# A change to a kernel

A Trainium2 kernel in raw Bass. Each change is traced through the code before it is run; then its result is given, and at the end why.

## The inputs

From the reference program:

~~~python
D_MODEL = 1024
BATCH = 1
SEQ = 1024
DEPTH = 2
N_MIXERS = 3
POOL_WINDOWS = (2, 4, 8, 16)
POOL_GROUPS = len(POOL_WINDOWS)
POOL_GROUP_DIM = D_MODEL // POOL_GROUPS
SGU_CHUNK = 128
SGU_WIDTH = D_MODEL
SGU_HEAD_DIM = 128
SGU_HEADS = SGU_WIDTH // SGU_HEAD_DIM
MLA_HEADS = 16
MLA_Q_LORA = 256
MLA_KV_LORA = 128
MLA_NOPE = 128
MLA_ROPE = 64
MLA_V = 128
ROPE_THETA = 10000.0
Q_BLOCK = 128
D_FF = 4 * D_MODEL
RMS_EPS = 1e-6
LN_EPS = 1e-5
MAX_POS_OFFSET = 4096
N_POOL_LAYERS = len(range(0, DEPTH, N_MIXERS))
N_SGU_LAYERS = len(range(1, DEPTH, N_MIXERS))
N_MLA_LAYERS = len(range(2, DEPTH, N_MIXERS))
DEPTH_2 = 1
GRID_W = 64
HEAD_DIM = 64
D_MIX = D_MODEL
A_HEADS = 8
A_KV_HEADS = 2
B_HEADS = 8
A_WIDTH = A_HEADS * HEAD_DIM
A_KV_WIDTH = A_KV_HEADS * HEAD_DIM
B_WIDTH = B_HEADS * HEAD_DIM
SPLITS = (A_WIDTH, A_KV_WIDTH, A_KV_WIDTH, A_WIDTH, B_WIDTH, B_WIDTH, B_WIDTH, B_WIDTH)
D_IN = sum(SPLITS)
AXIS_DIM = HEAD_DIM // 2
ROPE_PAIRS = AXIS_DIM // 2
def setup_inputs(seed=0):
    out = dict(first_inputs(seed))
    for name, value in second_inputs(seed + 1).items():
        if name != "x":
            out[name + "_2"] = value
    return out
def setup_inputs(seed=0):
    import zlib
    import numpy as np
    out = dict(_drawn_inputs(seed))
    spreads = {}
    factors = {'sgu_ln_g': 4.222,
     'sgu_ln_b': 8.0,
     'sgu_b_s': 2.808,
     'norm_gain_2': 8.0,
     'q_norm_a_2': 8.0,
     'k_norm_a_2': 8.0,
     'na_rpb_2': 35.89,
     'final_norm_gain_2': 7.776}
    for name, (base, spread) in spreads.items():
        noise = np.random.default_rng([zlib.crc32(name.encode()), seed]).standard_normal(out[name].shape)
        drawn = base * np.exp(spread * noise) if base else spread * noise
        out[name] = __import__('jax').numpy.asarray(drawn.astype(out[name].dtype))
    for name, factor in factors.items():
        out[name] = (out[name] * factor).astype(out[name].dtype)
    return out
~~~

## The kernel

This version passes the check below. Parts that the changes do not touch are left out, as marked.

~~~python
import concourse.bass as bass
import numpy as np
from concourse import mybir
F32 = mybir.dt.float32
F32R = mybir.dt.float32r
ALU = mybir.AluOpType
ACT = mybir.ActivationFunctionType
AX_X = mybir.AxisListType.X
P = 128
S = 1024
D = 1024
KT = D // P
NH = 2
H = S // NH
F = 4 * D
UC = 256
UNIT = KT * UC
# ... lines 18 to 21 left out
A_BANKS, D_BANKS = 2, 4
# ... lines 23 to 40 left out
NPASS = len(PASSES)
# ... lines 42 to 44 left out
PRODUCTS = (("S1", "T1", "D", True), ("A11", "B11", "A", True), ("S2", "T2", "B", True), ("S3", "T3", "C", True),
# ... lines 46 to 69 left out
STEPS = ("spatial_load start opening prepare ahead split weights_lo ada mods norm pool up down values normalise_v spatial gates mix "
         "resplit spill project rotation heads v_a silu plain vals attend_start attend attend_end split_x last_unit last "
         "c_again combine first_up first_tile first_sums fetch ops fast fetched_ada loads passes finish").split()
class Tally:
# ... lines 74 to 93 left out
    def loop(self, eng, count, per, body):
        start = dict(self.n)
        with eng.Fori(0, count) as i:
# ... lines 97 to 99 left out
        for name in self.n:
            assert name == "uc" or self.n[name] == start[name] + per.get(name, 0), name
            self.n[name] = start[name] + count * per.get(name, 0)
# ... lines 103 to 177 left out
def reach(eng, sem, count):
    if not isinstance(count, int) or count > 0:
        eng.wait_ge(sem, count)
def build(nc, x_in, cols_in, const_in, c_in, ada_w, ada_t, pool_w, sgu_in, sgu_ws, sgu_bs, sgu_out, w1, w2,
# ... lines 182 to 201 left out
    both = sb("both", [P, 4])
# ... lines 203 to 212 left out
    Whi = sb("Whi", [P, 2, UNIT], F32R)
# ... lines 214 to 302 left out
    PS_ALL = nc.alloc_psum_tensor("banks", [P, 8, H], F32)
    A, Dn, B6, B7 = PS_ALL[:, 0:2, :], PS_ALL[:, 2:6, :], PS_ALL[:, 6, :], PS_ALL[:, 7, :]
    SB_, TP, OB = PS_ALL[:, 0:4, :], PS_ALL[:, 4:6, :], PS_ALL[:, 6:8, :]
# ... lines 306 to 315 left out
    def normed_tile(which, n):
        return X[:, n % KT, half(n // KT)] if which in (1, 3) else NB[:, n % 4, :]
# ... lines 318 to 331 left out
    def operand_at(base, q, t=None):
        if q == 0 and t == NPASS - 1:
            q = 7
        slot, at = (base, q) if q < 4 else (1 - base, q - 4)
        return Whi[:, slot, at * H:(at + 1) * H], Wlo[:, slot, at * H:(at + 1) * H]
# ... lines 337 to 339 left out
        at = {(0, "S1"): 4 * UC, (0, "S2"): 5 * UC, (0, "S4"): 6 * UC, (1, "S1"): 6 * UC}.get((t, name))
# ... lines 341 to 356 left out
        s, at = (T.n["u"] + 2 + n % RAW // 4) % STAGES, n % 4 * H
# ... lines 358 to 369 left out
    def sq_tile(order, i):
        if order == "blocks":
# ... lines 372 to 387 left out
        at = 3 * KT + KH2 + k
# ... lines 389 to 393 left out
    def stats(hf, order="down"):
        if hf == 1 and order in ("pooled", "blocks"):
            return PS_ALL[:, 5 if order == "pooled" else 2, :]
        return (B6, A[:, 1, :])[hf]
    def pair_of(hf, v):
        return stats(hf, "blocks")[:, 0:8].rearrange("p (t v) -> p v t", v=2)[:, v, :]
    def tile(order, i):
        return (i // KT, i % KT) if order == "down" else (i % 4 // 2, 2 * (i // 4) + i % 2)
    def row_of(order, i):
        return 2 * OUT_ORDER[i // 4] + (0, 1, 1, 0)[i % 4] if order == "blocks" else tile(order, i)[1]
    def sums(order, hf):
        if order == "blocks":
# ... lines 406 to 409 left out
    def summed(order):
        return KT - 2 if order in ("pooled", "blocks") else KT - 1
# ... lines 412 to 421 left out
    def last_weights(c):
        if c < 2:
            slot = LAST_SLOT if c == 0 else 1 - LAST_SLOT
            return Whi[:, slot, :], Wlo[:, slot, :]
# ... lines 426 to 447 left out
    std_ready, both_ready, std1_ready = sem("std_ready"), sem("both_ready"), sem("std1_ready")
    x_rescaled = sem("x_rescaled")
    r1_own, r1_ready = sem("r1_own"), sem("r1_ready")
    rstd_own, rstd_ready = sem("rstd_own"), sem("rstd_ready")
# ... lines 452 to 536 left out
    def walk(eng, parts):
        do = {**dict.fromkeys(STEPS, nothing), **parts}
        T = Tally()
# ... lines 540 to 565 left out
        def norm(which, order="down"):
            do["norm"](T, which, order)
            count_norm(which == 4, order)
            T.add(b=16, h=16, g=1)
        def count_norm(dual=False, order="down"):
            T.add(q=2 * KT, s=0 if dual else adds(order, 2 * KT - 1),
                  st=2 * KT if dual else 6 if order in ("pooled", "blocks") else 4, n=2)
        do["start"](T)
        do["opening"](T)
        T.add(q=KT)
        do["pool"](T)
        T.add(u=21, ada=8, mod=4, w=2, c=1, b=16, g=1, d=16)
        T.n["un"] = T.n["u"]
        def mlp(l, after, then):
# ... lines 580 to 640 left out
            for t in range(NPASS):
                do["passes"](T, gate, l, t, base, then)
# ... lines 643 to 648 left out
        T.add(sp=1)
        norm(1, "pooled")
        mlp(0, src_values(0, 0), 2)
        do["spill"](T)
        T.add(sp=1)
        norm(2, "blocks")
# ... lines 655 to 672 left out
        T.add(c=4)
# ... lines 674 to 689 left out
        T.add(h=2 * KT)
        for j in range(4):
            step("project", src_in(sgu_out, j + 1) if j < 3 else src_in(w1[1], 0), dict(d=4),
                 j, mod[:, 1, 2 * KT:3 * KT], j == 0, 3)
        T.add(sp=1)
        norm(3, "project")
        mlp(1, src_in(w_in2, 0), 4)
        do["spill"](T)
        T.add(sp=1)
        norm(4, "blocks")
        ahead = [src_in(w_in2, c) for c in range(1, 13)] + [src_in(w_out2, c) for c in range(4)]
        for T.lead in range(2):
            do["ahead"](T, ahead[T.lead])
        T.lead = 2
# ... lines 704 to 708 left out
        T.add(c=-1)
        do["v_a"](T)
        T.add(a=2, c=1)
        step("silu", nxt(3), dict(a=4), 0)
        stores("vals", 0, P, P)
        T.add(d=8, o=8, ol=8)
# ... lines 715 to 742 left out
        T.add(x=2 * KT, d=16, h=2 * KT)
# ... lines 744 to 746 left out
    def load_head(eng, T, kind, i, e, what, ahead=0):
# ... lines 748 to 773 left out
    with block:
        @block.sync
        def _(sync):
# ... lines 777 to 907 left out
            def passes(T, gate, l, t, base, then):
# ... lines 909 to 938 left out
            def norm(T, which, order):
                if order == "blocks":
                    sync.wait_ge(stat_done, T("st", 2 * KT if which == 4 else 6))
# ... lines 942 to 950 left out
            def project(T, j, gate, first, then=None):
# ... lines 952 to 1040 left out
            walk(sync, dict(start=start, ahead=load, ada=lambda T, l, cc, q: load(T, src_ada(l, cc, q)),
                            split=load, opening=opening, pool=pool, spill=spill, fetch=fetch, first_tile=first_tile, fast=fast, passes=passes,
                            values=values, gates=gates,
                            split_x=split_x, project=project, norm=norm, spatial_load=spatial, c_again=c_again, rotation=rotation, finish=finish,
                            heads=heads, silu=silu, vals=vals, plain=plain, attend_start=attend_start, attend=attend))
        @block.gpsimd
        def _(pool):
# ... lines 1048 to 1059 left out
            def add_squares(T, order, i):
# ... lines 1061 to 1070 left out
                if order == "blocks" and k == 1:
# ... lines 1072 to 1090 left out
            def squares_of(T, j):
                for i in range(4 * j, 4 * j + 4):
                    add_squares(T, "pooled", i)
# ... lines 1094 to 1146 left out
            def passes(T, gate, l, t, base, then):
# ... lines 1148 to 1156 left out
                if then == 2:
                    for i in range(*{NPASS - 2: (0, 4), NPASS - 1: (4, 16)}.get(t, (0, 0))):
                        add_squares(T, "blocks", i)
            def project(T, j, gate, first, then=None):
                for i in range(4 * j, 4 * j + 4):
                    add_squares(T, "project", i)
# ... lines 1163 to 1242 left out
            walk(pool, dict(start=start, pool=pool_step, fast=fast, passes=passes,
                            spatial=spatial, project=project, heads=heads, attend=attend,
                            attend_end=attend_end, last=last))
        @block.scalar
        def _(act):
# ... lines 1248 to 1250 left out
            def split(T, src):
# ... lines 1252 to 1257 left out
                nc.scalar.activation(Whi[:, T.n["w"] % 2, :], stage[:, s, :], ACT.Copy).then_inc(w_hi, 1)
            def square(T, order, i, dual=False, flip=0):
                hf, k = tile(order, i)
                if order == "blocks":
# ... lines 1262 to 1268 left out
                else:
                    last_hf, last_k = tile(order, i - 2)
                    if last_k >= summed(order):
                        act.wait_ge(stat_done, T("st", 3 * last_hf + last_k - 4 if order == "pooled" else 2 * last_hf + 2))
# ... lines 1273 to 1275 left out
            def deviation(T, order, hf, dual=False):
                act.wait_ge(set_ready, 6)
                act.wait_ge(stat_done, T("st", complete(order, hf) if dual else (3 if order in ("pooled", "blocks") else 2) * (hf + 1)))
# ... lines 1279 to 1286 left out
            def norm_hi(T, which, n):
                hf, k = n // KT, n % KT
                shift = 0.0 if which == 4 else mod[:, which // 2, (which % 2) * 3 * KT + k:(which % 2) * 3 * KT + k + 1]
                act.wait_ge(tb_ready, T("b", n + 1))
                nc.scalar.activation(Hhi[:, k, half(hf)], normed_tile(which, n), ACT.Identity, bias=shift).then_inc(hi_done, 1)
            def completed(T, order, i, at, then):
                act.wait_ge(d_free, at)
                square(T, order, i, then == 4, 6 if then == 1 else 0)
            def opening(T):
                act.wait_ge(set_ready, 6)
                nc.scalar.activation(root[:], epsc[:, 0:1], ACT.Sqrt)
                for k in range(KT):
                    act.wait_ge(x_filled[k], 16)
                    nc.scalar.activation(XSQ[:, k, :], X[:, k, :], ACT.Square).then_inc(sq_done, 1)
                for hf in range(NH):
                    act.wait_ge(x_sum, hf + 1)
                    nc.scalar.activation(std1[:, hf, :], stats(hf)[:, 0:4], ACT.Sqrt, scale=1.0 / D,
                                         bias=epsc[:, 0:1]).then_inc(x_std, 1)
                act.wait_ge(c_row_in, 16)
                nc.scalar.activation(acc[:], acc[:], ACT.Silu).then_inc(c_ready, 1)
                nc.scalar.activation(root[:], epsc[:, 0:1], ACT.Sqrt)
                copy_row(0)
                copy_row(1)
            def copy_row(cc):
                act.wait_ge(row_ready, cc + 1)
                act.wait_ge(unit_done, 4 * cc + 4)
                for h in range(2):
                    nc.scalar.activation((rows[0:1, cc, half(h)] if cc < 2 else row2[0:1, 0, half(h)]),
                                         row_bank(cc, h), ACT.Copy).then_inc(row_copied, 1)
            def scaled(n):
                k = pooled_tile(n)
                act.wait_ge(po_ready, n + 1)
                nc.scalar.activation(PG[:, k, :], PO[:, k, :], ACT.Identity, scale=gain[:, 0, k:k + 1],
                                     bias=shift[:, k:k + 1]).then_inc(pooled_g, 1)
            def pool(T):
                act.wait_ge(gain_ready, 1)
                act.wait_ge(x_sum, NH)
                act.wait_ge(shift_ready, 1)
                for n in range(5):
                    scaled(n)
                copy_row(2)
                for n in range(5, KT):
                    scaled(n)
                squares_of(T, 0)
                squares_of(T, 1)
                act.wait_ge(stage_in[20 % STAGES], 16 * (20 // STAGES + 1))
                act.wait_ge(mod_done, 2)
                for h in range(2):
                    at = slice(h * UNIT // 2, (h + 1) * UNIT // 2)
                    nc.scalar.activation(Whi[:, 1, at], stage[:, 20 % STAGES, at], ACT.Copy).then_inc(w_hi, 1)
                squares_of(T, 2)
                squares_of(T, 3)
            def squares_of(T, j):
                for i in range(4 * j, 4 * j + 4):
                    completed(T, "pooled", i, i + 1, 1)
                    if i == 14:
                        deviation(T, "pooled", 0)
# ... lines 1344 to 1350 stand in the diff
                    norm_hi(T, which, n)
            def pass_hi(T, l, t, base, q):
                n = NPASS * l + t
                if q == 0:
                    act.wait_ge(pass_in[t % 2], 16 * (NPASS // 2 * l + t // 2 + 1))
                if PRODUCTS[q][0] in ("S1", "S3", "S2", "S4"):
                    act.wait_ge(ps_sums, 4 * n + ("S1", "S3", "S2", "S4").index(PRODUCTS[q][0]) + 1)
                nc.scalar.activation(pass_columns(t, operand_at(base, q, t)[0]), pass_source(T, t, q), ACT.Copy).then_inc(ps_hi, 1)
            def right_hi(T, l, p, q):
                n = len(SIDES) * p + q
                act.wait_ge(raw_in[n % RAW], 16 * (len(SIDES) * CHUNKS // RAW * l + n // RAW + 1))
                nc.scalar.activation(right_side(SIDES[q], p % KH2)[0], raw_tile(T, n), ACT.Copy).then_inc(raw_hi, 1)
            def passes(T, gate, l, t, base, then):
                o = PASSES[t][0]
                steps = right_steps(t)
                for q in order_of(t):
                    act.wait_ge(pass_done, done_by(l, t, q))
                    if q == 1 and t == FIRST_PASS[o]:
                        if t == 2:
                            act.wait_ge(t_stored["T3"], 16 * PAIRS * (l + 1))
                        nc.scalar.activation(UT[:, o, :], fast_bank("A", t), ACT.Copy).then_inc(u_begun, 1)
                    if t + 1 < NPASS:
                        pass_hi(T, l, t + 1, base, q)
                    if t == 0 and q == 0:
                        for p, r in right_steps(-1)[len(SIDES)]:
                            right_hi(T, l, p, r)
                    for p, r in steps[q]:
                        right_hi(T, l, p, r)
                    if t == NPASS - 1 and q == 3:
                        s = T.n["u"] % STAGES
                        act.wait_ge(stage_in[s], T.fill() * 16)
                        nc.scalar.activation(Whi[:, T.n["w"] % 2, :], stage[:, s, :], ACT.Copy).then_inc(w_hi, 1)
                    if t == NPASS - 1 and q == 0:
                        deviation(T, "blocks", 0, then == 4)
                    for i in SQUARED[then].get((t, q), ()):
                        block_square(T, l, i, then)
                for p, r in steps[len(SIDES)]:
                    right_hi(T, l, p, r)
                if t == NPASS - 1:
                    block_square(T, l, 15, then)
            def block_square(T, l, i, then):
                act.wait_ge(evicted, finished(l, i))
                square(T, "blocks", i, then == 4)
            def project(T, j, gate, first, then=None):
                if j == 0 and then is not None:
                    act.wait_ge(set_ready, 6)
                    nc.scalar.activation(root[:], epsc[:, 0:1], ACT.Sqrt)
                if then is not None:
                    for i in range(4):
                        completed(T, "project", 4 * j + i, T("d", i + 1), then)
# ... lines 1401 to 1640 left out
            walk(act, dict(start=start, prepare=prepare, v_a=v_a, split=split, opening=opening,
                           norm=norm, pool=pool, passes=passes, values=values, gates=gates,
                           combine=combine, first_tile=first_tile, ops=ops, fast=fast,
                           normalise_v=normalise_v, resplit=resplit, project=project, heads=heads,
                           split_x=split_x, last_unit=last_unit, last=last, vals=vals, silu=silu, plain=plain, attend=attend, attend_end=attend_end))
        @block.vector
        def _(dve):
# ... lines 1648 to 1675 left out
            def weights_lo(T, u, w, first, after):
# ... lines 1677 to 1679 left out
                ins = nc.vector.tensor_tensor(Wlo[:, w % 2, at], stage[:, u % STAGES, at],
                                              Whi[:, w % 2, at].bitcast(F32), ALU.subtract)
                if after == 2:
                    ins.then_inc(unit_done, 1)
            def make_gain(T, which):
                if which == 4:
# ... lines 1686 to 1691 left out
                l, sc = which // 2, (which % 2) * 3 * KT + KT
                dve.wait_ge(mod_done, T("mod"))
                nc.vector.scalar_tensor_tensor(out=gain[:, which, :], in0=mod[:, l, sc:sc + KT], scalar=1.0,
                                               in1=col(("mix_g", "mlp_g")[which % 2] + str(l)), op0=ALU.add,
                                               op1=ALU.mult).then_inc(gain_ready, 1)
            def invert(T, hf, dual=False):
                if dual:
                    dve.wait_ge(stat_done, T("st", complete("blocks", hf)))
                    reach(dve, std_ready, T("n", hf))
                    dve.wait_ge(std1_ready, hf + 1)
                    nc.vector.tensor_scalar(out=both[:], in0=pair_of(hf, 0), scalar1=EPS, scalar2=None,
                                            op0=ALU.mult).then_inc(dve_own, 1)
                    own[0] += 1
                    dve.wait_ge(dve_own, own[0])
                    nc.vector.tensor_tensor(both[:], both[:], pair_of(hf, 1), ALU.add) \
                        .then_inc(both_ready, 1)
                dve.wait_ge(std_ready, T("n", hf + 1))
                reach(dve, rstd_ready, T("n", hf))
                nc.vector.reciprocal(rstd[:], std[:]).then_inc(rstd_own, 1)
# ... lines 1711 to 1722 left out
            def normed(n):
                k = pooled_tile(n)
                for hf, bank in enumerate((B7, B6)):
# ... lines 1726 to 1728 left out
                    nc.vector.scalar_tensor_tensor(out=PH[:, n % 2, PAD + hf * H:PAD + (hf + 1) * H],
                                                   in0=X[:, k, half(hf)], scalar=0.5 if k < 2 else 1.0, in1=bank,
# ... lines 1731 to 1737 left out
            def pooled(n):
# ... lines 1739 to 1752 left out
            def first_mods(count, *columns):
                dve.wait_ge(ada_sum, count)
# ... lines 1755 to 1758 left out
            def pool(T):
                for n in range(6):
                    normed(n)
                    pooled(n)
# ... lines 1763 to 1783 left out
                    if q == 2:
                        T.add(mod=2)
                        mods(T, 0, 3)
                        T.add(mod=-2)
                        add_pooled(3)
                T.add(mod=3)
                dve.wait_ge(unit_done, 20)
                mods(T, 0, 4)
                T.add(u=-20, ada=-8, mod=-3)
            def add_pooled(j):
                for i in range(4 * j, 4 * j + 4):
                    hf, k = i % 4 // 2, KT - 2 - 2 * j + i % 2
                    dve.wait_ge(d_ready, i + 1)
                    nc.vector.scalar_tensor_tensor(out=X[:, k, half(hf)], in0=pooled_bank(i),
                                                   scalar=pg[:, k:k + 1], in1=X[:, k, half(hf)],
                                                   op0=ALU.mult, op1=ALU.add).then_inc(d_free, 1)
            def split_lo(T, i, out_lo, out_hi):
                dve.wait_ge(hi_done, T("h", i + 1))
                nc.vector.tensor_tensor(out_lo, TA[:, i % 2, :], out_hi.bitcast(F32),
                                        ALU.subtract).then_inc(lo_done, 1)
            def norm_scaled(T, which, n):
                hf, k = n // KT, n % KT
                if k == 0:
                    dve.wait_ge(rstd_ready, T("n", hf + 1))
                dve.wait_ge(gain_ready, T("g", 1))
                if which in (2, 4):
                    reach(dve, lo_done, T("h", n - 3))
                elif n == 0:
                    dve.wait_ge(x_stored, 16 * KT * T("sp"))
                nc.vector.scalar_tensor_tensor(out=normed_tile(which, n), in0=X[:, k, half(hf)],
                                               scalar=gain[:, which, k:k + 1], in1=(B7, Dn[:, 0, :])[hf],
                                               op0=ALU.mult, op1=ALU.mult).then_inc(tb_ready, 1)
            def norm_lo(T, which, n):
                hf, k = n // KT, n % KT
                shift = 0.0 if which == 4 else mod[:, which // 2, (which % 2) * 3 * KT + k:(which % 2) * 3 * KT + k + 1]
                dve.wait_ge(hi_done, T("h", n + 1))
                nc.vector.scalar_tensor_tensor(out=Hlo[:, k, half(hf)], in0=normed_tile(which, n), scalar=shift,
                                               in1=Hhi[:, k, half(hf)].bitcast(F32), op0=ALU.add,
                                               op1=ALU.subtract).then_inc(lo_done, 1)
            def norm(T, which, order):
                if which in (1, 3):
                    make_gain(T, which)
                    at = 3 * KT
                    nc.vector.tensor_tensor(shift_gap[:], mod[:, which // 2, at + KH2:at + KT], mod[:, which // 2, at:at + KH2],
                                            ALU.subtract).then_inc(gap_ready, 1)
                if order != "blocks":
                    invert(T, 0)
                if order == "pooled":
                    dve.wait_ge(w_hi, 2)
# ... lines 1833 to 1839 stand in the diff
                    if n >= 1:
                        norm_lo(T, which, n - 1)
            def right_sum(T, l, name, k):
                if name == "T1":
                    dve.wait_ge(lo_done, T("h"))
                    a, b = X[:, k, half(1)], X[:, k, half(0)]
                elif name == "T3":
                    dve.wait_ge(tb_ready, T("b", KH2 + k + 1 - KT))
                    dve.wait_ge(sums_lo, 16 * l + k + 1)
                    a, b = X[:, KH2 + k, half(1)], X[:, k, half(1)]
                elif name == "T2":
                    dve.wait_ge(sums_made, 16 * l + k + 1)
                    a, b = X[:, KH2 + k, half(1)], X[:, k, half(0)]
                else:
                    dve.wait_ge(sums_made, 16 * l + 2 * KH2 + k + 1)
                    a, b = X[:, KH2 + k, half(0)], X[:, KH2 + k, half(1)]
                nc.vector.tensor_tensor(sum_place(name, k), a, b, ALU.subtract).then_inc(sums_made, 1)
            def combine(T, l, name):
                for k in range(KH2 if name in SUMS else 0):
                    right_sum(T, l, name, k)
                for k in range(KH2 if name in SUMS else 0):
                    n = 16 * l + KH2 * SUMS.index(name) + k
                    hi, lo = right_side(name, k)
                    dve.wait_ge(sums_hi, n + 1)
                    if name == "T1" and k == 0:
                        dve.wait_ge(gap_ready, l + 1)
                    nc.vector.scalar_tensor_tensor(out=lo, in0=sum_place(name, k), scalar=sum_shift(l, name, k),
                                                   in1=hi.bitcast(F32), op0=ALU.add, op1=ALU.subtract).then_inc(sums_lo, 1)
            def operand_lo(T, g, base, q):
                hi, lo = operand_at(base, q)
                dve.wait_ge(op_hi, 7 * g + q + 1)
                nc.vector.tensor_tensor(columns_of(lo), operand_source(T.n["u"] % STAGES, q), columns_of(hi).bitcast(F32),
                                        ALU.subtract).then_inc(unit_done if q == 6 else op_lo, 1)
            def weight_sum(T, g, name, free):
                s = T.n["u"] % STAGES
                if name == "S1":
                    dve.wait_ge(stage_in[s], T.fill() * 16)
                    if free is not None:
                        dve.wait_ge(unit_done, free)
                    out, a, b, op = columns_of(S_sum[:]), raw_block(s, 1, 0), raw_block(s, 1, 1), ALU.add
                elif name == "S3":
                    out, a, b, op = raw_block(s, 1, 0), raw_block(s, 0, 0), raw_block(s, 1, 0), ALU.subtract
                elif name == "S2":
                    dve.wait_ge(w_sums, 4 * g + 1)
                    dve.wait_ge(op_lo, 6 * g + 1)
                    out, a, b, op = columns_of(S_sum[:]), columns_of(S_sum[:]), raw_block(s, 0, 0), ALU.subtract
                else:
                    dve.wait_ge(w_sums, 4 * g + 3)
                    dve.wait_ge(op_lo, 6 * g + 3)
# ... lines 1889 to 1901 left out
            def join(g, n, out, product, bank, other):
                dve.wait_ge(product_done, 7 * g + product + 1)
                nc.vector.tensor_tensor(out, fast_bank(bank, g), other, ALU.add).then_inc(joined, 1)
# ... lines 1905 to 1954 left out
                join(g, 1, U1[:], 3, "C", U2[:])
                dve.wait_ge(joined, 5 * g + 2)
                join(g, 2, m_full["22"][:], 0, "D", U1[:])
                after(3)
                after(4)
                if p == 0:
                    dve.wait_ge(f_sums, 8 * l + 3)
                    dve.wait_ge(f_stored[0][0], 16 * (2 * l + 2))
                join(g, 3, m_full["21"][:], 5, "C", U2[:])
                after(5)
                if p == 0:
                    dve.wait_ge(f_stored[0][1], 16 * (2 * l + 2))
                join(g, 4, m_full["12"][:], 6, "D", U2[:])
                after(6)
            def evict(l, t, gate, name):
                o, at = PASSES[t][0], {"D1": ("D", 0, "22"), "A1": ("A", 1, None), "B": ("B", 2, None), "C1": ("C", 3, "22"),
                                       "A2": ("A", 4, "11"), "C2": ("C", 5, "21"), "D2": ("D", 6, "12")}
                u = UT[:, o, :]
                if name in at:
                    bank, q, b = at[name]
                    dve.wait_ge(pass_done, done_by(l, t, q))
                    source = fast_bank(bank, t)
                else:
                    source, b = u, name[1:]
                if b is None:
                    if t == FIRST_PASS[o]:
                        dve.wait_ge(u_begun, OUTS * l + t + 1)
                    else:
                        dve.wait_ge(evicted, evicted_by(l, t, name) - 1)
                    nc.vector.tensor_tensor(u, source, u, ALU.add).then_inc(evicted, 1)
                    return
                x, k = out_tile(t, b)
                if t == FIRST_PASS[o] and b in ("22", "11"):
                    dve.wait_ge(x_filled[k], 16 * (l + 2))
                dve.wait_ge(evicted, evicted_by(l, t, name) - 1)
                nc.vector.scalar_tensor_tensor(out=x, in0=source, scalar=gate[:, k:k + 1], in1=x, op0=ALU.mult,
                                               op1=ALU.add).then_inc(evicted, 1)
            def passes(T, gate, l, t, base, then):
                steps = right_steps(t)
                if t == NPASS - 3:
                    make_gain(T, then)
                for q in order_of(t):
                    for of, name in evictions(t, q):
                        evict(l, of, gate, name)
                    if t + 1 < NPASS:
                        pass_lo(T, l, t + 1, base, q)
                    if t == 0 and q == 0:
                        for p, r in right_steps(-1)[len(SIDES)]:
# ... lines 2003 to 2014 stand in the diff
                for n, t in enumerate(tokens):
                    dve.wait_ge(a_free, T("a", n + 1))
                    nc.vector.bn_stats(bstat[:, t, c, :], V[:, t, half(c)]).then_inc(bs_own, 1)
            def offsets():
                dve.wait_ge(ws_loaded, 32)
                dve.wait_ge(row_sum, 1)
                for h in range(KT):
                    bank = (B6, B7)[h // 4]
                    nc.vector.scalar_tensor_tensor(out=bs[:, h, :], in0=bank[:, h % 4 * P:(h % 4 + 1) * P],
                                                   scalar=col("ln_b")[:, h:h + 1], in1=bs[:, h, :],
                                                   op0=ALU.mult, op1=ALU.add).then_inc(bs_ready, 1)
            def normalise_v(T):
                for i in range(KT):
                    dve.wait_ge(bs_own, KT + i + 1)
                    ins = nc.vector.bn_aggr(mv[:, i, :], bstat[:, i].rearrange("p b s -> p (b s)"))
                ins.then_inc(v_norm, 1)
                offsets()
                dve.wait_ge(v_std, 1)
                chained(nc.vector.reciprocal(vrs[:], vstd[:]))
                for i in range(KT):
                    ins = nc.vector.tensor_scalar(out=V[:, i, :], in0=V[:, i, :], scalar1=mv[:, i, 0:1],
                                                  scalar2=vrs[:, i:i + 1], op0=ALU.subtract, op1=ALU.mult)
                ins.then_inc(v_norm, 1)
            def prepare(T, j):
                for h in range(2):
                    dve.wait_ge(hi_done, T("h", 2 * h + 1))
                    nc.vector.tensor_tensor(WSlo[:, h, :], ws[:, 2 * j + h, :], WShi[:, h, :].bitcast(F32),
                                            ALU.subtract).then_inc(lo_done, 1)
                    dve.wait_ge(hi_done, T("h", 2 * h + 2))
                    nc.vector.tensor_tensor(Vlo[:, h], V[:, :, (2 * j + h) * P:(2 * j + h + 1) * P],
                                            Vhi[:, h].bitcast(F32), ALU.subtract).then_inc(lo_done, 1)
            def mix(T, j):
                for h in range(2):
                    head = 2 * j + h
                    for hf in range(NH):
                        i = 2 * h + hf
                        dve.wait_ge(d_ready, T("d", i + 1))
                        dve.wait_ge(a_free, T("a"))
                        dve.wait_ge(bs_ready, KT)
                        bank = Dn[:, i % D_BANKS, :]
                        chained(nc.vector.scalar_tensor_tensor(
                            out=bank.rearrange("p (n t) -> p n t", t=P), in0=bank.rearrange("p (n t) -> p n t", t=P),
                            scalar=col("ln_g")[:, head:head + 1],
                            in1=bs[:, head:head + 1, :].broadcast_to([P, 4, P]), op0=ALU.mult, op1=ALU.add))
                        nc.vector.tensor_tensor(X[:, head, half(hf)], bank, X[:, head, half(hf)],
                                                ALU.mult).then_inc(d_free, 1)
                        if j == 3 and i < 3:
                            for k in (2 * i, 2 * i + 1):
# ... lines 2063 to 2088 left out
            def last(T):
                for i in range(2 * KT):
# ... lines 2091 to 2102 left out
                    if i == 11:
                        invert(T, 0)
# ... lines 2105 to 2107 left out
                invert(T, 1)
                for n in range(KT, 2 * KT):
                    scaled(T, n)
            def scaled(T, n):
# ... lines 2112 to 2114 left out
                nc.vector.scalar_tensor_tensor(out=X[:, k, half(hf)], in0=X[:, k, half(hf)],
                                               scalar=col("final2")[:, k:k + 1], in1=(B7, Dn[:, 0, :])[hf],
                                               op0=ALU.mult, op1=ALU.mult).then_inc(x_scaled, 1)
            def project(T, j, gate, first, then=None):
# ... lines 2119 to 2156 left out
            def head_norm(r):
                if r >= 0:
# ... lines 2159 to 2163 left out
                    nc.vector.scalar_tensor_tensor(out=QN[:, r % 2, :], in0=copies[r % len(copies)][:], scalar=g,
                                                   in1=B6, op0=ALU.mult, op1=ALU.mult).then_inc(qn_done, 1)
            def head_rope(T, r, hf, i):
                if r >= 0:
                    dve.wait_ge(rot_ready, r + 1)
                    chained(nc.vector.tensor_tensor(RT[:, 1, :], B7, rope[:, 1, half(hf)], ALU.mult))
# ... lines 2170 to 2195 left out
            def row_maxima(T, u, kind, n):
# ... lines 2197 to 2200 left out
                else:
# ... lines 2202 to 2209 left out
                    bank = SB_[:, 2 * (u % 2):2 * (u % 2) + n // m, 0:m]
                    nc.vector.memset(top_score[:, u % 2:u % 2 + 1], 0.0)
                    nc.vector.tensor_tensor_reduce(out=scores, in0=bank, in1=bias[u // QT % 2][:, b0:b0 + n].rearrange("p (b n) -> p b n", n=m), scale=-1.0,
# ... lines 2213 to 2264 left out
            walk(dve, dict(start=start, prepare=prepare, ada=ada, fetched_ada=ada, mods=mods, weights_lo=weights_lo,
                           opening=opening, norm=norm, pool=pool, passes=passes, values=values,
                           combine=combine, ops=ops, fast=fast,
                           normalise_v=normalise_v, mix=mix, resplit=resplit, project=project,
# ... lines 2269 to 2272 left out
        def _(pe):
# ... lines 2274 to 2278 left out
            def weights(T, at):
                c = T.n["c"] % 2
                return Whi[:, c, at:at + P], Wlo[:, c, at:at + P]
# ... lines 2282 to 2297 left out
            def both_stats(T, i):
                hf, k = tile("blocks", i)
                pe.wait_ge(sq_done, T("q", i + 1))
                pe.wait_ge(g_sq_ready, 2)
                stat(T, hf, sq_tile("blocks", i), k == 0, k == KT - 1, g_sq[:, row_of("blocks", i), :], "blocks")
            def block_stats(T, hf):
                pe.wait_ge(sum_done, T("s", adds("blocks", 9 + 2 * hf)))
                stat(T, hf, sums("blocks", hf), True, False, order="blocks")
                for i in (12 + 2 * hf, 13 + 2 * hf):
                    pe.wait_ge(sq_done, T("q", i + 1))
                    stat(T, hf, sq_tile("blocks", i), False, i % 2 == 1, order="blocks")
            def spread(T, hf, bank):
                pe.wait_ge(rstd_own, T("n", hf + 1))
                if T.n["n"] == 0:
                    pe.wait_ge(const_loaded, 16)
                along_columns(bank).then_inc(rstd_ready, 1)
            def along_columns(bank, values=rstd):
                for t in range(4):
                    ins = nc.tensor.matmul(bank[:, t * P:(t + 1) * P], values[:, t:t + 1].broadcast_to([P, P]),
                                           con("ident"), start=True, stop=True)
                return ins
            def ada_rows(u):
                cc, q = u // 4, u % 4
                if u == 0:
                    pe.wait_ge(c_ready, 1)
                if u == 8:
                    pe.wait_ge(x_std, 2)
                pe.wait_ge(stage_in[u % STAGES], 16 * (u // STAGES + 1))
                for k in range(2):
                    for h in range(2):
                        ins = nc.tensor.matmul(row_bank(cc, h), c_act[:, 2 * q + k:2 * q + k + 1],
                                               stage[:, u % STAGES, k * D + h * H:k * D + (h + 1) * H],
                                               start=q + k == 0, stop=q + k == 4)
                        if q == 3 and k == 1 and h == 0:
                            ins.then_inc(row_ready, 1)
                ins.then_inc(unit_done, 1)
            def turn_rows(cc):
                pe.wait_ge(row_copied, 2 * cc + 2)
                row = rows[0:1, cc] if cc < 2 else row2[0:1, 0]
                for j in range(KT):
                    ins = nc.tensor.matmul(mod_columns(cc)[:, j:j + 1], row[:, j * P:(j + 1) * P], ones[0:1, 0:1],
                                           start=True, stop=True)
                return ins
            def opening(T):
                for hf in range(NH):
                    pe.wait_ge(x_paired, hf + 1)
                    for t in range(4):
                        at = hf * H + t * P
                        ins = nc.tensor.matmul(stats(hf)[:, t:t + 1], XSQ[:, 0, at:at + P], ones[:, 0:1],
                                               start=t == 0, stop=t == 3)
                    ins.then_inc(x_sum, 1)
                pe.wait_ge(const_loaded, 16)
                for hf, bank in enumerate((B7, B6)):
                    pe.wait_ge(x_rstd, hf + 1)
                    for t in range(4):
                        ins = nc.tensor.matmul(bank[:, t * P:(t + 1) * P], std1[:, hf, t:t + 1].broadcast_to([P, P]),
                                               con("ident"), start=True, stop=True)
                    ins.then_inc(x_spread, 1)
                for u in range(9):
                    ada_rows(u)
# ... lines 2358 to 2363 stand in the diff
                    pooled_seven(T, 1)
                elif order == "blocks":
                    block_stats(T, 1)
                else:
                    first_seven(T, order, 1)
                    eighth(T, order, 1)
                pe.wait_ge(tb_ready, T("b"))
                if order != "blocks":
                    spread(T, 0, B7)
                if which != 4 and order != "pooled":
                    spread(T, 1, Dn[:, 0, :])
                stay_busy(T, 4 if which == 4 else 7)
            def stay_busy(T, count):
                pe.wait_ge(w_hi, T("w"))
                c = T.n["c"] % 2
                for _ in range(count):
                    nc.tensor.matmul(B6, Whi[:, c, 0:P], Whi[:, c, 0:H], start=True, stop=True)
            def pool_group(T, j):
                g = 3 - j
                for i in range(4):
                    hf, d, n = i // 2, i % 2, 4 * j + i
                    reach(pe, d_free, n - 6 if n < 12 else n - 4)
                    if n == 4:
                        pe.wait_ge(tb_ready, 2 * KT)
                    for kk in range(2):
                        pe.wait_ge(pooled_g, 2 * j + kk + 1)
                        w = (2 * g + kk) * 2 * P + d * P
                        ins = nc.tensor.matmul(pooled_bank(n), PW[:, w:w + P], PG[:, 2 * g + kk, half(hf)],
                                               start=kk == 0, stop=kk == 1)
                    ins.then_inc(d_ready, 1)
            def pooled_seven(T, hf):
                pe.wait_ge(sum_done, T("s", adds("pooled", 9 + 2 * hf)))
                if hf == 1:
                    pe.wait_ge(d_free, 2 * KT)
                stat(T, hf, sums("pooled", hf), True, False, order="pooled")
            def pooled_last(T, hf):
                for i in (12 + 2 * hf, 13 + 2 * hf):
                    pe.wait_ge(sq_done, T("q", i + 1))
                    stat(T, hf, SQ[:, i % 2, :], False, i % 2 == 1, order="pooled")
            def pool(T):
                for u in (9, 10, 11):
                    ada_rows(u)
                pe.wait_ge(pool_w_loaded, 16)
                pe.wait_ge(mod_done, 1)
                pool_group(T, 0)
                turn_rows(2).then_inc(ada_sum, 1)
                pool_group(T, 1)
                pool_group(T, 2)
                pool_group(T, 3)
                pooled_seven(T, 0)
                pooled_last(T, 0)
            def gates(T, j):
                up(T)
            def up(T):
                pe.wait_ge(unit_done, T("uc"))
                for hf in range(NH):
                    for f in range(FT):
                        reach(pe, a_free, T("a", hf * FT + f - A_BANKS + 1))
                        for k in range(KT):
                            tile_of_up(T, up_bank(hf * FT + f), hf, f, k)
            def tile_of_up(T, bank, hf, f, k):
                ins = product(bank, weights(T, k * UC + f * P),
                              (Hhi[:, k, half(hf)], Hlo[:, k, half(hf)]), k == 0, k == KT - 1)
                if k == KT - 1:
                    ins.then_inc(a_ready, 1)
            def first_up(T, l, unit):
                pe.wait_ge(unit_done, T("uc"))
                if unit == 0:
# ... lines 2432 to 2448 left out
            def fast(T, l, p, base, unit, last):
                g = T.n["f"]
                for q, (_, side, bank, first) in enumerate(PRODUCTS):
# ... lines 2452 to 2471 left out
                    for k in range(KH2):
                        at = slice(k * P, (k + 1) * P)
                        ins = product(fast_bank(bank, g), (hi[:, at], lo[:, at]), right_side(side, k),
                                      first and k == 0, k == KH2 - 1, not first)
                    ins.then_inc(product_done, 1)
            def passes(T, gate, l, t, base, then):
                n = NPASS * l + t
                o, p0, p1 = PASSES[t]
                for q in order_of(t):
                    _, side, bank, first = PRODUCTS[q]
# ... lines 2482 to 2513 left out
                    for p in range(p0, p1):
                        at = slice((p - p0) * P, (p - p0 + 1) * P)
                        ins = product(fast_bank(bank, t), (hi[:, at], lo[:, at]), right_side(side, p % KH2),
                                      first and p == p0, p == p1 - 1, not first)
                    ins.then_inc(pass_done, 1)
                    if t == NPASS - 1 and q == 6:
                        spread(T, 0, B7)
                    if t == NPASS - 1 and then == 4 and q != 1:
                        for i in SQUARED[then].get((t, LAST_ORDER[LAST_ORDER.index(q) - 1]), ()):
                            both_stats(T, i)
                    if t == NPASS - 1 and then == 2 and q == 0:
                        block_stats(T, 0)
            def spatial(T):
                pe.wait_ge(ws_masked, KT)
                pe.wait_ge(a_free, T("a", -8))
                for g, bank in enumerate((B6, B7)):
                    ins = nc.tensor.matmul(bank, ones[:], ws[:, 4 * g:4 * g + 4, :], start=True, stop=True)
# ... lines 2531 to 2548 left out
            def value_part(T, c, kh, tokens, slot, k_first=False):
                ks = range(4 * kh, 4 * kh + 4)
                for t, k in [(t, k) for k in ks for t in tokens] if k_first else [(t, k) for t in tokens for k in ks]:
# ... lines 2552 to 2560 left out
                    bank, tok, w = value_bank(c, t), slice(t * P, (t + 1) * P), slice(k % 4 * H, (k % 4 + 1) * H)
                    nc.tensor.matmul(bank, Hhi[:, k, tok], Whi[:, slot, w], start=k == 0, stop=False)
                    nc.tensor.matmul(bank, Hhi[:, k, tok], Wlo[:, slot, w], start=False, stop=False)
                    ins = nc.tensor.matmul(bank, Hlo[:, k, tok], Whi[:, slot, w], start=False, stop=k == KT - 1)
# ... lines 2565 to 2576 left out
            def project(T, j, gate, first, then=None):
                pe.wait_ge(unit_done, T("uc"))
                for i in range(4):
# ... lines 2580 to 2587 left out
                    if then is not None and 4 * j + i == 14:
                        reach(pe, std_ready, T("n"))
                        pe.wait_ge(bs_ready, KT)
                        first_seven(T, "project", 0)
                    if then is not None and 4 * j + i == 15:
                        eighth(T, "project", 0)
# ... lines 2594 to 2604 left out
            def last(T):
                for i in range(2 * KT):
# ... lines 2607 to 2621 left out
                    if i == 12:
                        spread(T, 0, B7)
# ... lines 2624 to 2671 left out
            def head_spread(r):
                if r >= 0:
                    pe.wait_ge(hx_done, r + 1)
                    reach(pe, qn_done, r)
                    for t in range(4):
                        ins = nc.tensor.matmul(B6[:, t * P:(t + 1) * P], HX[:, t, :], con("ident"),
                                               start=True, stop=True)
                    ins.then_inc(hs_ready, 1)
            def rotate(r):
                if r >= 0:
                    pe.wait_ge(qn_done, r + 1)
                    reach(pe, rf_done, r)
                    nc.tensor.matmul(B7, con("rot"), QN[:, r % 2, :], start=True, stop=True).then_inc(rot_ready, 1)
            def plain(T, what, head):
                project(T, 0, None, False)
# ... lines 2687 to 2716 left out
            def vals(T, head, at, n):
                pe.wait_ge(unit_done, T("uc"))
                c = T.n["c"] % 2
                for i in range(QT):
                    reach(pe, d_free, T("d", i - D_BANKS + 1))
                    tok, bank = slice(i * P, (i + 1) * P), Dn[:, i % D_BANKS, 0:n]
                    for k in range(KT):
                        w = slice(k * UC + at, k * UC + at + n)
                        nc.tensor.matmul(bank, Hhi[:, k, tok], Whi[:, c, w], start=k == 0, stop=False)
                        nc.tensor.matmul(bank, Hhi[:, k, tok], Wlo[:, c, w], start=False, stop=False)
                        ins = nc.tensor.matmul(bank, Hlo[:, k, tok], Whi[:, c, w], start=False, stop=k == KT - 1)
                    ins.then_inc(d_ready, 1)
            def scores(T, u, kind, n, before):
# ... lines 2730 to 2738 left out
                for at in range(0, n, m):
                    bank = SB_[:, 2 * (u % 2) + at // m, 0:m]
                    q = QS[:, e, qt * P:(qt + 1) * P]
                    nc.tensor.matmul(bank, q, KH[:, e, k0 + at:k0 + at + m], start=True, stop=False)
                    ins = nc.tensor.matmul(bank, q, KL[:, e, k0 + at:k0 + at + m], start=False, stop=True)
# ... lines 2744 to 2788 left out
            walk(pe, dict(start=start, v_a=v_a, opening=opening, norm=norm,
                          pool=pool, passes=passes, spatial=spatial, values=values, gates=gates, mix=mix,
                          first_up=first_up, fast=fast,
                          project=project, last=last, heads=heads, vals=vals,
# ... lines 2793 to 2824 left out
    both = np.concatenate([full.reshape(P, -1), inner.reshape(P, -1)], axis=1)
# ... lines 2826 to 2861 left out
~~~

## The check

Each version is built for the chip and then run in the instruction-level simulator with its race detector on. The run must end, and the outputs must be finite and agree with the reference within bounds. A version can fail by a data race, a semaphore race, a deadlock, NaN or inf, wrong values, a read of memory that it has not written, or a refusal by the build. The simulator fills memory that was never written with NaN and refuses most reads of bytes that still belong to an earlier tile.

## Change 1, to the kernel above

~~~diff
--- before.py
+++ after.py
@@ -1344,7 +1344,7 @@
             def norm(T, which, order):
                 if order == "project":
                     deviation(T, order, 0)
-                at = 4 if order == "pooled" else 2 if which == 4 else 0
+                at = 4 if order == "pooled" else 2 if order == "blocks" else 0
                 for n in range(2 * KT):
                     if n == at:
                         deviation(T, order, 1, which == 4)
@@ -1833,7 +1833,7 @@
                     nc.vector.tensor_tensor(Wlo[:, 1, :], stage[:, 20 % STAGES, :], Whi[:, 1, :].bitcast(F32),
                                             ALU.subtract).then_inc(unit_done, 1)
                 for n in range(2 * KT + 1):
-                    if n == (6 if order == "pooled" else 2):
+                    if n == (6 if order == "pooled" else 0 if order == "project" else 2):
                         invert(T, 1, which == 4)
                     if n < 2 * KT:
                         norm_scaled(T, which, n)
@@ -2003,12 +2003,11 @@
                             right_lower(T, l, p, r)
                     for p, r in steps[q]:
                         right_lower(T, l, p, r)
-                    if t == NPASS - 1 and q == 4:
+                    if t == NPASS - 1 and q == 0:
+                        invert(T, 0, then == 4)
                         dve.wait_ge(w_hi, T("w", 1))
                         nc.vector.tensor_tensor(Wlo[:, T.n["w"] % 2, :], stage[:, T.n["u"] % STAGES, :],
                                                 Whi[:, T.n["w"] % 2, :].bitcast(F32), ALU.subtract).then_inc(unit_done, 1)
-                    if t == NPASS - 1 and q == 0:
-                        invert(T, 0, then == 4)
                 for p, r in steps[len(SIDES)]:
                     right_lower(T, l, p, r)
             def values(T, c, tokens):
@@ -2358,6 +2357,8 @@
                 turn_rows(0)
                 turn_rows(1).then_inc(ada_sum, 1)
             def norm(T, which, order):
+                if which in (2, 3):
+                    stay_busy(T, 5)
                 if which == 4:
                     both_stats(T, 15)
                 elif order == "pooled":
~~~

### Trace

1. The hunks, in order.
 - ACT `norm`: `at` becomes 2 for every "blocks" norm. Only norm 2 changes (0 to 2). It moves `deviation(T, order, 1, ...)`, `std` and `std_ready`.
 - DVE `norm`: `invert(T, 1, ...)` moves from n == 2 to n == 0 for "project" (norm 3). It touches `rstd`, `rstd_own`, and the waits on `std_ready` and `rstd_ready`.
 - DVE `passes`: in the last pass the `Wlo` subtraction moves from q == 4 to q == 0, behind `invert(T, 0, ...)`. It touches `Wlo`, `stage`, `w_hi`, `unit_done`.
 - PE `norm`: `stay_busy(T, 5)` is added at the head for norms 2 and 3. It writes B6 (PSUM bank 6, all 512 columns), reads `Whi`, waits on `w_hi`.

2. Hunk 1, norm 2. Does ACT wait on DVE in a circle? ACT now runs `norm_hi` for n = 0 and 1 first, which need `act.wait_ge(tb_ready, T("b", n + 1))`, counts 1 and 2. DVE makes `norm_scaled` 0 and 1 before its `invert(T, 1, ...)` at n == 2. Trip 0 needs `rstd_ready` at `T("n", 1)`, from PE's `spread(T, 0, B7)` in the last pass. So tb_ready 1 and 2 arrive, ACT makes deviation 1 at n == 2, and DVE's invert follows. For n = 8, `rstd_ready` at `T("n", 2)` comes from `spread(T, 1, Dn[:, 0, :])`. No circle closes.

3. Hunk 2, norm 3. `invert(T, 0)` then `invert(T, 1)` stand back to back. Is `rstd` overwritten before PE has read the first half? `reach(dve, rstd_ready, T("n", hf))` with hf = 1 waits for the increment on spread 0's last matmul. That spread waits on `rstd_own` and, before it, `tb_ready` at `T("b")`, the count of earlier norms. ACT makes deviation 1 at n == 0, ahead of any `norm_hi`, so `std_ready` at `T("n", 2)` needs no new tile from DVE. This closes without a cycle.

4. Hunk 3. DVE at q == 0 now waits for `std_ready` and then `w_hi` at `T("w", 1)`; ACT makes that split at q == 3 and the deviation at q == 0. Can ACT be stopped before q == 3 by DVE? That depends on `LAST_ORDER`, which is left out. The old subtraction at q == 4 needed the same split. Nothing printed settles it as a failure.

5. Hunk 4, norm 2. Does the new B6 write destroy sums ACT still needs? `stats(0, "blocks")` is B6, filled by `block_stats(T, 0)` at q == 0 of the last pass. PE issues `spread(T, 0, B7)` at q == 6, where `pe.wait_ge(rstd_own, T("n", hf + 1))` follows DVE's reciprocal, which waited `std_ready`, set by ACT's deviation. That spread needs these very sums, so the B6 read is finished before norm 2 begins. The half 1 sums go to `PS_ALL[:, 2, :]`, a different bank. Norm 2 closes.

6. Hunk 4, norm 3. `stats(0, "project")` is again B6. PE fills it in project j = 3: `first_seven(T, "project", 0)` at tile 14 and `eighth(T, "project", 0)` at tile 15. Who reads it, and when? ACT's `norm` has `if order == "project": deviation(T, order, 0)`, after ACT's whole `project`, including `completed` for tile 15. That call waits `d_free` at `T("d", i + 1)` with i = 3, DVE's eviction of the last tile, which needs PE's last product.

7. PE's side after that last product: norm 3 begins with `stay_busy`, whose only wait is `pe.wait_ge(w_hi, T("w"))`. Could `w_hi` stand for the deviation? It counts ACT weight splits already counted by the walk before norm 3, so it can be met before ACT enters `norm`. `std_ready` for half 0 is set only after square 15; no printed wait after the last product asks for it. The printed `stay_busy` call adds no such wait.

8. By hand: PE finishes tile 15 and issues five `nc.tensor.matmul(B6, ..., start=True, stop=True)`. Meanwhile DVE evicts tile 15, ACT squares it, and only then takes the square root of the sums in B6. The first of the five overwrites all 512 columns, the sums included. The old `stay_busy` stood after `spread(T, 0, B7)`, hence after `rstd_own` and that read. The Trainium skill's PSUM page says engines sharing a bank and quadrant need a semaphore guard, and colliding reads return wrong data.

9. Operands of the added matmuls: `Whi[:, c, 0:P]` and `0:H` are covered by the `w_hi` wait; the output fills one bank. Nothing is refused there.

10. Ranking: the unordered PE write against ACT's read of B6 in norm 3 comes first. Wrong norm values for half 0 would follow from it. The open question in step 4 is weaker. The forecast is a data race on B6, reported by the detector.

Verdict before the run: it fails with a data race (chance of passing: 4 in 100).

### Result

The version failed with a data race.

~~~text
PsumBankConflict: PSUM bank conflict (core 0): Activation READ(banks) and the earlier PE WRITE(banks) both use PSUM bank 6, partitions 0-31, and nothing orders them: the earlier instruction is PE instruction #4272 and engine Activation is only synchronized with PE instructions through #4269.
Prior Instruction I-19649 :  PE Matmult out=[dt.float32@banks_set+3072:[[4096, 128], [1, 512]]] in=[dt.float32r@Whi_67_set+2048:[[4096, 128], [1, 512]], dt.float32r@Whi_67_set+2048:[[4096, 128], [1, 128]]] start_tensor_calc=True stop_tensor_calc=True tile_size=(128, 128) tile_position=(0, 0) 
Current Instruction I-5526 : ACT Activation wait:S[rstd_own]>=4 out=[dt.float32@std_58_set:[[4, 128], [1, 4]]] in=[dt.float32@banks_set+3072:[[4096, 128], [1, 4]], dt.float32@epsc_52_set:[[3, 128], [1, 1]], 0.0009765625, 0] func=ActivationFunctionType.Sqrt  update:S[std_ready]++1
~~~

## Trying a fix

Steps 7 and 8 found this fault. The PE matmult, #4272, is a `stay_busy(T, 5)` write to bank 6; Activation, synchronized through #4269, is norm 3's half 0 deviation, `rstd_own` >= 4. PE must first wait for that deviation's `std_ready`, 5.

~~~diff
--- before.py
+++ after.py
@@ -2359,4 +2359,5 @@
             def norm(T, which, order):
                 if which in (2, 3):
+                    pe.wait_ge(std_ready, T("n", 1))
                     stay_busy(T, 5)
                 if which == 4:
~~~

ACT raises `std_ready` to 5 on completing the half 0 square root, so all five matmuls follow its read of B6. That root needs project statistics and earlier `rstd_own` counts and stands behind square 15 on ACT, none of which needs PE's norm 3, so no circle should close. In norm 2 the wait for 3 is already met through `spread(T, 0, B7)`. The remaining risk is a fault hidden after this point, in norm 3's earlier `invert` or the second last pass. Chance of passing: 86 in 100.

The patched version passed the check.

The pass confirms that `std_ready` at `T("n", 1)`, 5 in norm 3, puts PE's writes behind ACT's read; the patched version was not run on a chip. It cures the fault and keeps all four hunks. It gives up the overlap of the five matmuls with ACT's last square and root, and it also puts the half 1 statistics behind that root. In norm 2 the wait is redundant. No hunk was tested alone, and no other place needs mending.

## Why change 1 failed

The rule is the PSUM page's in the Trainium skill: guard by bank and quadrant, since colliding reads return wrong data. Before the change, `spread(T, 0, B7)` stood ahead of the only `stay_busy` in `norm`. Its wait on `rstd_own` follows the reciprocal, `std_ready` and therefore the read. A chip could be harmed too, by the collision or by overwritten sums; not run.

The trace in hindsight. Steps 6 to 8 decided it. Step 2 says "counts 1 and 2"; these are offsets over `T("b")`, to which the printed pool and norm 1 lines add 16 each, so at least 33 and 34. Its ordering argument survives. Step 4 rested on the left-out `LAST_ORDER`; the patched version keeps that move and passes, so its doubt closes in the simulator. Step 7 leaned on the printed waits after PE's last product, and the message settles that no ordering hides elsewhere. Step 5 cleared norm 2 through `rstd_own`; the patched version keeps that call and passes, and the wait added before it is already implied by that chain.

To carry over. When warm-up matmuls move ahead of a wait, find the last reader of the PSUM bank they overwrite for each norm order, and check that a wait still before them implies that read has finished.
